# Query-norm sums gathered through a selector matmul, paired 32-row matmuls in the block inverse, and retuned stream pacing

A Trainium2 kernel in Tile, reviewed for correctness before it was run.

## The reference

~~~python
import math
import jax, jax.numpy as jnp
from jax import lax
import numpy as np
D_MODEL = 1024
BATCH = 1
SEQ = 2048
DEPTH = 2
N_MIXERS = 2
PLE_DIM = 256
EPS = 1e-6
NEG_INF = -1e30
H_A = 8
D_NOPE = 128
D_V = 128
D_CQ = 256
D_C = 256
H_I = 8
D_I = 128
TOPK_MAX = 256
Q_BLOCK = 128
N_BUCKETS = 32
MAX_DISTANCE = 128
A_WIDTH = H_A * D_V
A_IN = D_CQ + D_C + D_I + H_I + A_WIDTH
H_B = 8
D_K = 128
D_VB = 128
CONV_W = 4
CHUNK = 64
B_QKV = H_B * (2 * D_K + D_VB)
B_WIDTH = H_B * D_VB
B_IN = B_QKV + 2 * H_B + B_WIDTH
N_LAYERS_A = len(range(0, DEPTH, N_MIXERS))
N_LAYERS_B = len(range(1, DEPTH, N_MIXERS))
kernel_name = "hybrid_dsa_gated_deltanet_trunk"
def rms_norm(x, gain=None):
    xf = x.astype(jnp.float32)
    y = xf * lax.rsqrt(jnp.mean(xf * xf, axis=-1, keepdims=True) + EPS)
    if gain is not None:
        y = y * gain.astype(jnp.float32)
    return y.astype(x.dtype)
def l2_norm(x):
    return x * lax.rsqrt(jnp.sum(x * x, axis=-1, keepdims=True) + EPS)
def t5_bucket(rel):
    max_exact = N_BUCKETS // 2
    rel = jnp.maximum(rel, 0)
    rel_f = jnp.maximum(rel, 1).astype(jnp.float32)
    log_ratio = jnp.log(rel_f / max_exact) / math.log(MAX_DISTANCE / max_exact)
    large = max_exact + (log_ratio * (N_BUCKETS - max_exact)).astype(jnp.int32)
    large = jnp.minimum(large, N_BUCKETS - 1)
    return jnp.where(rel < max_exact, rel, large)
def causal_conv(x, conv_w):
    c = x.shape[-1]
    w = conv_w.shape[0]
    return lax.conv_general_dilated(
        x, conv_w[:, None, :].astype(x.dtype), window_strides=(1,), padding=[(w - 1, 0)],
        dimension_numbers=("NWC", "WIO", "NWC"), feature_group_count=c)
def sparse_latent_attention(q_lat, q_idx, w_idx, c_kv, k_idx, rel_bias, topk):
    b, s = q_lat.shape[0], q_lat.shape[1]
    nb = s // Q_BLOCK
    key_pos = jnp.arange(s, dtype=jnp.int32)
    def to_blocks(a):
        return jnp.moveaxis(a.reshape(b, nb, Q_BLOCK, *a.shape[2:]), 1, 0)
    def one_block(args):
        qb, qib, wb, start = args
        qpos = start + jnp.arange(Q_BLOCK, dtype=jnp.int32)
        idx_logits = jnp.einsum("bqhd,bsd->bqhs", qib, k_idx)
        score = jnp.einsum("bqhs,bqh->bqs", jax.nn.relu(idx_logits), wb).astype(jnp.float32)
        causal = key_pos[None, :] <= qpos[:, None]
        score = jnp.where(causal[None], score, NEG_INF)
        _, sel = lax.top_k(score, topk)
        valid = sel <= qpos[None, :, None]
        c_sel = jax.vmap(lambda c, i: c[i])(c_kv, sel)
        logits = jnp.einsum("bqhc,bqkc->bqhk", qb, c_sel).astype(jnp.float32)
        bias = rel_bias[t5_bucket(qpos[None, :, None] - sel)]
        logits = logits + jnp.moveaxis(bias, -1, 2).astype(jnp.float32)
        logits = jnp.where(valid[:, :, None, :], logits, NEG_INF)
        prob = jax.nn.softmax(logits, axis=-1).astype(c_sel.dtype)
        return jnp.einsum("bqhk,bqkc->bqhc", prob, c_sel)
    starts = jnp.arange(nb, dtype=jnp.int32) * Q_BLOCK
    out = lax.map(one_block, (to_blocks(q_lat), to_blocks(q_idx), to_blocks(w_idx), starts))
    return jnp.moveaxis(out, 0, 1).reshape(b, s, H_A, D_C)
def dsa_mixer(h, w_in, g_cq, w_uq, w_uk, g_q, g_kv, w_iq, w_uv, w_out, rel_bias):
    b, s, _ = h.shape
    proj = h @ w_in
    c_q, c_kv, k_idx, w_idx, z = jnp.split(
        proj, [D_CQ, D_CQ + D_C, D_CQ + D_C + D_I, D_CQ + D_C + D_I + H_I], axis=-1)
    c_q = rms_norm(c_q, g_cq)
    q_nope = jnp.einsum("bsc,chd->bshd", c_q, w_uq)
    q_lat = jnp.einsum("bshd,hdl->bshl", q_nope, w_uk)
    q_lat = rms_norm(q_lat, g_q) * (D_C ** -0.5)
    c_kv = rms_norm(c_kv, g_kv)
    q_idx = jnp.einsum("bsc,chd->bshd", c_q, w_iq) * (D_I ** -0.5)
    k_idx = rms_norm(k_idx)
    w_idx = w_idx * (H_I ** -0.5)
    topk = min(TOPK_MAX, s // 4)
    o_lat = sparse_latent_attention(q_lat, q_idx, w_idx, c_kv, k_idx, rel_bias, topk)
    o = jnp.einsum("bshl,hlv->bshv", o_lat, w_uv).reshape(b, s, A_WIDTH)
    return (o * jax.nn.silu(z)) @ w_out
def chunked_gated_delta_rule(q, k, v, g, beta):
    b, s, h, dk = q.shape
    dv = v.shape[-1]
    n = s // CHUNK
    def chunk4(a):
        return a.reshape(b, n, CHUNK, h, a.shape[-1]).transpose(0, 3, 1, 2, 4)
    qc, kc, vc = chunk4(q), chunk4(k), chunk4(v)
    gc = jnp.cumsum(g.reshape(b, n, CHUNK, h).transpose(0, 3, 1, 2), axis=-1)
    bc = beta.reshape(b, n, CHUNK, h).transpose(0, 3, 1, 2)
    t_idx = jnp.arange(CHUNK)
    incl = t_idx[:, None] >= t_idx[None, :]
    strict = t_idx[:, None] > t_idx[None, :]
    diff = gc[..., :, None] - gc[..., None, :]
    decay = jnp.where(incl, jnp.exp(jnp.where(incl, diff, 0.0)), 0.0)
    kb = kc * bc[..., None]
    lower = jnp.where(strict, jnp.einsum("bhntd,bhnjd->bhntj", kb, kc) * decay, 0.0)
    a_mat = lower + jnp.eye(CHUNK, dtype=jnp.float32)
    rhs = jnp.concatenate([vc * bc[..., None], kb * jnp.exp(gc)[..., None]], axis=-1)
    sol = lax.linalg.triangular_solve(a_mat, rhs, left_side=True, lower=True)
    u_pre, w_dec = sol[..., :dv], sol[..., dv:]
    aqk = jnp.where(incl, jnp.einsum("bhntd,bhnjd->bhntj", qc, kc) * decay, 0.0)
    q_dec = qc * jnp.exp(gc)[..., None]
    k_dec = kc * jnp.exp(gc[..., -1:] - gc)[..., None]
    c_dec = jnp.exp(gc[..., -1])
    def step(state, xs):
        u_p, w_d, a_qk, q_d, k_d, cd = xs
        u = u_p - jnp.einsum("bhck,bhkv->bhcv", w_d, state)
        o = jnp.einsum("bhck,bhkv->bhcv", q_d, state) + jnp.einsum("bhct,bhtv->bhcv", a_qk, u)
        state = state * cd[..., None, None] + jnp.einsum("bhck,bhcv->bhkv", k_d, u)
        return state, o
    xs = tuple(jnp.moveaxis(a, 2, 0) for a in (u_pre, w_dec, aqk, q_dec, k_dec, c_dec))
    state0 = jnp.zeros((b, h, dk, dv), jnp.float32)
    _, o = lax.scan(step, state0, xs)
    return o.transpose(1, 0, 3, 2, 4).reshape(b, s, h, dv)
def gdn_mixer(h, w_in, conv_w, a_log, dt_bias, g_o, w_out):
    b, s, _ = h.shape
    proj = h @ w_in
    qkv, beta_raw, a_raw, z = jnp.split(proj, [B_QKV, B_QKV + H_B, B_QKV + 2 * H_B], axis=-1)
    qkv = jax.nn.silu(causal_conv(qkv, conv_w))
    q, k, v = jnp.split(qkv, [H_B * D_K, 2 * H_B * D_K], axis=-1)
    q = l2_norm(q.reshape(b, s, H_B, D_K).astype(jnp.float32)) * (D_K ** -0.5)
    k = l2_norm(k.reshape(b, s, H_B, D_K).astype(jnp.float32))
    v = v.reshape(b, s, H_B, D_VB).astype(jnp.float32)
    beta = jax.nn.sigmoid(beta_raw.astype(jnp.float32))
    g = -jnp.exp(a_log.astype(jnp.float32)) * jax.nn.softplus(
        a_raw.astype(jnp.float32) + dt_bias.astype(jnp.float32))
    o = chunked_gated_delta_rule(q, k, v, g, beta).astype(h.dtype)
    o = rms_norm(o, g_o).reshape(b, s, B_WIDTH)
    return (o * jax.nn.silu(z)) @ w_out
def setup_inputs(seed: int = 0) -> dict:
    key = jax.random.key(seed)
    ks = jax.random.split(key, 24)
    f32 = jnp.float32
    def dense(k, shape, fan_in):
        return jax.random.normal(k, shape, f32) * (fan_in ** -0.5)
    def gain(k, shape):
        return 1.0 + 0.05 * jax.random.normal(k, shape, f32)
    dt = jnp.exp(jax.random.uniform(ks[17], (N_LAYERS_B, H_B), f32, math.log(1e-3), math.log(1e-1)))
    return {
        "x": jax.random.normal(ks[0], (BATCH, SEQ, D_MODEL), f32),
        "p": jax.random.normal(ks[1], (DEPTH, BATCH, SEQ, PLE_DIM), f32),
        "norm_w": gain(ks[2], (DEPTH, D_MODEL)),
        "a_w_in": dense(ks[3], (N_LAYERS_A, D_MODEL, A_IN), D_MODEL),
        "a_g_cq": gain(ks[4], (N_LAYERS_A, D_CQ)),
        "a_w_uq": dense(ks[5], (N_LAYERS_A, D_CQ, H_A, D_NOPE), D_CQ),
        "a_w_uk": dense(ks[6], (N_LAYERS_A, H_A, D_NOPE, D_C), D_NOPE),
        "a_g_q": gain(ks[7], (N_LAYERS_A, D_C)),
        "a_g_kv": gain(ks[8], (N_LAYERS_A, D_C)),
        "a_w_iq": dense(ks[9], (N_LAYERS_A, D_CQ, H_I, D_I), D_CQ),
        "a_w_uv": dense(ks[10], (N_LAYERS_A, H_A, D_C, D_V), D_C),
        "a_w_out": dense(ks[11], (N_LAYERS_A, A_WIDTH, D_MODEL), A_WIDTH),
        "rel_bias": 0.5 * jax.random.normal(ks[12], (N_BUCKETS, H_A), f32),
        "b_w_in": dense(ks[13], (N_LAYERS_B, D_MODEL, B_IN), D_MODEL),
        "b_conv_w": dense(ks[14], (N_LAYERS_B, CONV_W, B_QKV), CONV_W),
        "b_a_log": jnp.log(jax.random.uniform(ks[15], (N_LAYERS_B, H_B), f32, 1.0, 16.0)),
        "b_dt_bias": dt + jnp.log(-jnp.expm1(-dt)),
        "b_g_o": gain(ks[16], (N_LAYERS_B, D_VB)),
        "b_w_out": dense(ks[18], (N_LAYERS_B, B_WIDTH, D_MODEL), B_WIDTH),
        "ple_norm": gain(ks[19], (DEPTH, D_MODEL)),
        "ple_w_gate": dense(ks[20], (DEPTH, D_MODEL, D_MODEL), D_MODEL),
        "ple_w_proj": dense(ks[21], (DEPTH, PLE_DIM, D_MODEL), PLE_DIM),
    }
def reference(x, p, norm_w, a_w_in, a_g_cq, a_w_uq, a_w_uk, a_g_q, a_g_kv, a_w_iq, a_w_uv,
              a_w_out, rel_bias, b_w_in, b_conv_w, b_a_log, b_dt_bias, b_g_o, b_w_out,
              ple_norm, ple_w_gate, ple_w_proj):
    for i in range(DEPTH):
        h = rms_norm(x, norm_w[i])
        j = i // N_MIXERS
        if i % N_MIXERS == 0:
            y = dsa_mixer(h, a_w_in[j], a_g_cq[j], a_w_uq[j], a_w_uk[j], a_g_q[j], a_g_kv[j],
                          a_w_iq[j], a_w_uv[j], a_w_out[j], rel_bias)
        else:
            y = gdn_mixer(h, b_w_in[j], b_conv_w[j], b_a_log[j], b_dt_bias[j], b_g_o[j], b_w_out[j])
        x = x + y
        gate = jax.nn.sigmoid(rms_norm(x, ple_norm[i]) @ ple_w_gate[i])
        x = x + gate * (p[i] @ ple_w_proj[i])
    return x
_drawn_inputs = setup_inputs
def setup_inputs(seed=0):
    import zlib
    import numpy as np
    out = dict(_drawn_inputs(seed))
    spreads = {}
    factors = {'a_g_cq': 4.68,
     'a_g_q': 8.0,
     'a_g_kv': 8.0,
     'ple_norm': 33.745,
     'b_a_log': 4.634,
     'b_g_o': 8.0}
    for name, (base, spread) in spreads.items():
        noise = np.random.default_rng([zlib.crc32(name.encode()), seed]).standard_normal(out[name].shape)
        drawn = base * np.exp(spread * noise) if base else spread * noise
        out[name] = __import__('jax').numpy.asarray(drawn.astype(out[name].dtype))
    for name, factor in factors.items():
        out[name] = (out[name] * factor).astype(out[name].dtype)
    return out
~~~

## The kernel before

This version passed the check below.

Parts that the change does not touch are left out, as marked.

~~~python
import itertools
import math
from contextlib import ExitStack, contextmanager, nullcontext
import concourse.bass as bass
import concourse.tile as tile
from concourse import mybir
from concourse.masks import make_identity
from concourse._compat import with_exitstack
F32 = mybir.dt.float32
F32R = mybir.dt.float32r
BF16 = mybir.dt.bfloat16
I32 = mybir.dt.int32
AF = mybir.ActivationFunctionType
ALU = mybir.AluOpType
AX = mybir.AxisListType
PSUM = bass.MemoryType.PSUM
P = 128
S = 2048
D = 1024
KD = D // P
NB = S // P
SB = 512
NSB = S // SB
H = 8
NC = 8
W = NC * P
EPS = 1e-6
TOPK = 256
BIG = 1e30
PEN = 2.0 ** 100
FAR = 2.0 ** 110
@with_exitstack
def tile_trunk(ctx: ExitStack, tc: tile.TileContext, a: dict, out: bass.AP):
    nc = tc.nc
    cpool = ctx.enter_context(tc.tile_pool(name="const", bufs=1))
    dram = ctx.enter_context(tc.tile_pool(name="dr", bufs=1, space=bass.MemoryType.DRAM))
# ... lines 37 to 39 left out
    def scope(name, ps=False):
        nonlocal psum
        with ExitStack() as st:
            pools.append(st.enter_context(tc.tile_pool(name=name, bufs=1, reuse_waits="tile")))
            if ps:
                psum = st.enter_context(tc.tile_pool(name=name + "_ps", bufs=1, space=PSUM, reuse_waits="tile"))
            yield pools[-1]
            pools.pop()
    def T(tag, bufs, shape, name, dt=F32, where=None):
        return (where or pools[-1]).tile(shape, dt, tag=tag, bufs=bufs, name=name)
# ... lines 50 to 53 left out
    def ps(tag, bufs, name, cols=512):
        return psum.tile([P, cols], F32, tag=tag, bufs=bufs, name=name)
# ... lines 56 to 68 left out
    def mm3_step(dst, ah, al, bh, bl, first, last):
        nc.tensor.matmul(dst, ah, bh, start=first, stop=False)
        nc.tensor.matmul(dst, ah, bl, start=False, stop=False)
        nc.tensor.matmul(dst, al, bh, start=False, stop=last)
    def mm3(dst, pairs):
        n = len(pairs)
        for i, p in enumerate(pairs):
# ... lines 76 to 106 left out
    cq_d = dram.tile([NSB, P, 2, 2, SB], F32, name="cq_d")
    ckv_d = dram.tile([NSB, P, 2, 2, SB], F32, name="ckv_d")
    pen_d = dram.tile([NB, P, S], BF16, name="pen_d")
    zT_d = dram.tile([H, P, S], F32, name="zT_d")
    q_d = dram.tile([H, NSB, P, SB], F32, name="q_d")
    k_d = dram.tile([H, P, S], F32, name="k_d")
    v_d = dram.tile([H, P, S], F32, name="v_d")
    yT_d = [dram.tile([P, H, S], F32, name=f"yT{i}_d") for i in range(2)]
    rb_d = dram.tile([H, 24 * 384], F32, name="rb_d")
    lt_d = [dram.tile([NC, 4, 32, 32], F32, name=f"lt{i}_d") for i in range(16)]
    iv_d = [dram.tile([P, 256], F32, name=f"iv{i}_d") for i in range(16)]
    gc_d = [dram.tile([NC, H, P], F32, name=f"gc{i}_d") for i in range(2)]
    hT_d = dram.tile([NSB, P, KD, 2, SB], F32, name="hT_d")
    wo_d = dram.tile([H, P, 2, D], F32, name="wo_d")
    x2_d = dram.tile([S, D], F32, name="x2_d")
    x3_d = dram.tile([S, D], F32, name="x3_d")
# ... lines 123 to 130 left out
    COLS = [0, 128, 512, 256, 384] + [648 + c * P for c in range(H)]
# ... lines 132 to 197 left out
    def latents(sb, kidx, wi_all):
# ... lines 199 to 213 left out
        def norm(cs, n, gains, outs, name):
            crs, sq = [], None
            for c in cs:
                ck = chunk(hT, weights(c), f"{name}_{c}")
                while True:
                    try:
                        next(ck)
# ... lines 221 to 224 left out
                cr, sq1 = T("cr", 3, [P, SB], f"{name}cr{c}"), T("sq", 2, [P, SB], f"{name}sq{c}")
                nc.scalar.activation(cr, pp, AF.Copy)
                if sq is None:
                    nc.gpsimd.tensor_tensor(sq1, cr, cr, ALU.mult)
# ... lines 229 to 233 left out
            def steps():
                yield
                pn = ps("pp", 4, f"{name}ss")
                for b in range(4):
                    nc.tensor.matmul(pn[:, b:b + 1], sq[:, b * P:(b + 1) * P], ones[:, 0:1], start=True, stop=True)
                r = rstd(pn[:, 0:4], 1.0 / n, 4, f"{name}r")
                yield
                pb = ps("pp", 4, f"{name}pb")
                for b in range(4):
                    nc.tensor.transpose(pb[:, b * P:(b + 1) * P], r[:, b:b + 1].to_broadcast([P, P]), ident)
                for i, (cr, g) in enumerate(zip(crs, gains)):
                    nc.vector.tensor_tensor(cr, pb, cr, ALU.mult)
                    if isinstance(outs, list):
# ... lines 247 to 252 left out
        def between(stream, steps):
            n = 0
            while True:
                try:
                    v = next(stream)
# ... lines 258 to 271 left out
        nc.sync.dma_start(cq_d[sb], f32(cq))
        if sb + 1 < NSB or GROUPS[0][0] != sb:
            st1.pop(("cq", sb))
        next(s2)
# ... lines 276 to 284 left out
        wT = T("wT", 1, [16, SB], f"wT{sb}")
        nc.scalar.activation(wT, pw[:16], AF.Copy, scale=(8.0 ** -0.5) * (128.0 ** -0.5))
        next(s, None)
        yield at()
        pw = ps("pp", 4, f"pwt{sb}")
        for b in range(4):
            nc.tensor.transpose(pw[:, b * 16:b * 16 + 16], wT[:, b * P:(b + 1) * P], ident[:16, :16])
        wt = T("wt", 1, [P, 4, 16], f"wt{sb}")
        nc.scalar.activation(wt, pw[:, 0:64].rearrange("p (b n) -> p b n", b=4), AF.Copy)
        nc.vector.tensor_tensor(wi_all[:, sb], wt[:, :, 0:8], wt[:, :, 8:16], ALU.add)
        for _ in s:
            pass
    def gates_z(sb):
# ... lines 298 to 305 left out
        order = [(c, kh, x) for c in heads for kh in range(2) for x in range(2)]
        ws = {n: st1["wz", c, kh, x] for n, (c, kh, x) in enumerate(order) if ("wz", c, kh, x) in st1}
        for key in [k for k in st1 if k[0] == "wz"]:
            st1.pop(key)
# ... lines 310 to 313 left out
        n = 0
        for i, c in enumerate(heads):
            pz = [ps("pp", 4, f"pz{sb}_{c + x}") for x in range(2)]
            for kh in range(2):
# ... lines 318 to 323 left out
                for k in range(4):
                    yield (2 * i + kh + k / 4) / H
                    for x in range(2):
                        h = hT[kh * 4 + k]
                        mm3_step(pz[x], w[x][:, 0, k], w[x][:, 1, k], h[:, 0], h[:, 1],
                                 kh == 0 and k == 0, kh == 1 and k == 3)
            for x in range(2):
                z = T("o", 2, [P, SB], f"z{sb}_{c + x}")
                nc.scalar.activation(z, pz[x], AF.Silu)
                nc.sync.dma_start(zT_d[c + x, :, sb * SB:(sb + 1) * SB], z)
    def index(sb, kidx, wi_all, score, keys):
        if ("cq", sb) not in st1:
            st1["cq", sb] = T("wB", 2, [P, 2, 2, SB], f"cq{sb}", F32R, where=pre)
            nc.sync.dma_start(f32(st1["cq", sb]), cq_d[sb])
        cq = st1["cq", sb]
        if "qi" not in st1:
            st1["qi"] = T("wB", 2, [P, 2, 2, SB], "qi", F32R, where=pre)
        blocks = [b for b in range(4) if sb * 4 + b >= 2]
        per = sum(sb * 4 + b + 1 for b in blocks) * 0.1775 + 1.0468
        total = per * H
        qs = {}
        def query(h):
            raw = T("wiqr", 1, [P, 2, P], f"wiq_raw{sb}_{h}", where=keys)
            nc.sync.dma_start(raw, a["a_w_iq"][:, h * P:(h + 1) * P].rearrange("(k p) n -> p k n", p=P))
            wq = T("wiq", 2, [P, 2, 2, P], f"wiq{sb}_{h}", F32R, where=keys)
            split_sb(raw, wq[:, 0], wq[:, 1])
            pq = ps("pp", 4, f"qi{sb}_{h}")
            mm3(pq, [(wq[:, 0, k], wq[:, 1, k], cq[:, 0, k], cq[:, 1, k]) for k in range(2)])
            q2 = st1["qi"][:, h % 2]
            split(pq, q2[:, 0], q2[:, 1])
            qs[h] = q2
        query(0)
        at = 1.0468
        for h in range(H):
            for x, b in enumerate(blocks):
                i = sb * 4 + b
                n = (i + 1) * P
                ts_ = slice(b * P, (b + 1) * P)
                w = wi_all[:, sb, b, h:h + 1]
                for s0 in range(0, n, 1024):
                    yield at / total
                    sc = score[i]
                    s1 = min(n, s0 + 1024)
                    at += (s1 - s0) / P * 0.1775
                    pl = ps("il", 2, f"il{sb}_{b}_{h}_{s0}", 1024)
                    rl = T("rl", 3, [P, 1024], f"rl{sb}_{b}_{h}_{s0}")
                    for c0 in range(s0, s1, 512):
                        c1 = min(s1, c0 + 512)
                        mm3(pl[:, c0 - s0:c1 - s0],
                            [(qs[h][:, 0, ts_], qs[h][:, 1, ts_], kidx[0][:, c0:c1], kidx[1][:, c0:c1])])
                    nc.scalar.activation(rl[:, :s1 - s0], pl[:, :s1 - s0], AF.Relu)
                    if h == 0:
                        d0 = n - P if s1 == n else s1
                        if d0 > s0:
                            nc.vector.tensor_scalar(sc[:, s0:d0], rl[:, :d0 - s0], w, 1.0, ALU.mult, ALU.mult)
                        if s1 == n:
                            nc.vector.scalar_tensor_tensor(sc[:, d0:n], rl[:, d0 - s0:n - s0], w, cmask, ALU.mult, ALU.add)
                    else:
                        nc.vector.scalar_tensor_tensor(sc[:, s0:s1], rl[:, :s1 - s0], w, sc[:, s0:s1],
                                                       ALU.mult, ALU.add)
                if x == 0 and h + 1 < H:
                    query(h + 1)
# ... lines 386 to 399 left out
    LAGQ = 2
    def proj_q():
        cqs = [latent(cq_d, 0)]
        ws, Gs = {}, {}
        def ahead(h):
            if h < H:
                raw = T("raw", 3, [P, 2, 2, P], f"wuqr{h}", where=pre)
                for x, key in enumerate(("a_w_uq", "a_w_ukT")):
                    nc.sync.dma_start(raw[:, x], a[key][:, h * P:(h + 1) * P].rearrange("(k p) n -> p k n", p=P))
                ws[h] = T("w", 4, [P, 3, 2, P], f"wuq{h}", F32R)
                split_sb(raw[:, 0], ws[h][:, 0], ws[h][:, 1])
                Gs[h] = raw[:, 1]
        def gram(h):
            raw = Gs[h]
            pg = ps("pp", 4, f"pG{h}")
            for k in range(2):
                nc.tensor.matmul(pg[:, :P], raw[:, k], raw[:, k], start=(k == 0), stop=(k == 1))
            Gs[h] = ws[h][:, 2]
            split(pg[:, :P], Gs[h][:, 0], Gs[h][:, 1])
        ahead(0)
        gram(0)
        psc = T("psc", 1, [P, H, NB], "psc")
        psq = ps("pp", 4, "psq")
        late, sums = [], []
        def add():
            m, qg = sums.pop(0)
            for b in range(4):
                nc.tensor.matmul(psq[:, m * 4 + b:m * 4 + b + 1], qg[:, b * P:(b + 1) * P], ones[:, 0:1],
                                 start=True, stop=True)
        for n in range(H * NSB + LAGQ):
            h, sb = n // NSB, n % NSB
            at = n / (H * NSB + LAGQ)
            yield at
            if h < H:
                if sb == 0 and h + 1 < H:
                    ahead(h + 1)
                if sb == 2 and h + 1 < H:
                    gram(h + 1)
                if h == 0 and sb + 1 < NSB:
                    cqs.append(latent(cq_d, sb + 1))
                w, cq = ws[h], cqs[sb]
                pq = ps("pp", 4, f"pq{h}_{sb}")
                mm3(pq, [(w[:, 0, k], w[:, 1, k], cq[:, 0, k], cq[:, 1, k]) for k in range(2)])
                q2 = T("w", 4, [P, 2, SB], f"q2{h}_{sb}", F32R)
                qf = T("raw", 3, [P, SB], f"qf{h}_{sb}", where=pre)
                nc.scalar.activation(qf, pq, AF.Copy)
                split_sb(qf, q2[:, 0], q2[:, 1])
                nc.sync.dma_start(q_d[h, sb], qf)
                late.append((n, q2, qf))
            if sums:
                add()
            if n >= LAGQ:
                yield at + 0.0179
                m, lq, lf = late.pop(0)
                G = Gs[m // NSB]
                pg = ps("pp", 4, f"pgq{m}")
                mm3(pg, [(G[:, 0], G[:, 1], lq[:, 0], lq[:, 1])])
                qg = T("o", 2, [P, SB], f"qg{m}")
                nc.vector.tensor_tensor(qg, pg, lf, ALU.mult)
                sums.append((m, qg))
                if m == H * NSB - 1:
                    add()
        flat = psc.rearrange("p h b -> p (h b)")
        nc.vector.tensor_scalar(flat, psq[:, :H * NB], 0.0, EPS * 256.0, ALU.max, ALU.add)
        nc.scalar.activation(qinv, psc, AF.Sqrt)
        nc.scalar.activation(small[:, 1:2], qinv[:, 0, 0:1], AF.Exp, scale=-1.0)
        nc.vector.reciprocal(qscale, qinv)
    def proj_k():
        cs = [T("c8", 4, [P, 2, 2, SB], "ckv0", F32R)]
        def weights(j):
            return head_weights(a["a_w_ukT"], f"wk{j}", j * 256, 256, g_q)
        ws = {0: weights(0)}
        st1["ckv"] = cs
        nc.sync.dma_start(f32(cs[0]), ckv_d[0])
        for j in range(4):
            for sb in range(NSB):
                if sb == 0 and j + 1 < 4:
                    ws[j + 1] = weights(j + 1)
                if j == 0 and sb + 1 < NSB:
                    cs.append(latent(ckv_d, sb + 1))
                w, ckv = ws[j], cs[sb]
                for x in range(2):
                    yield (j * NSB + sb + 0.5 * x) / (4 * NSB)
                    h, cols = j * 2 + x, slice(x * P, (x + 1) * P)
                    pk = ps("pp", 4, f"pk{h}_{sb}")
                    mm3(pk, [(w[:, 0, k, cols], w[:, 1, k, cols], ckv[:, 0, k], ckv[:, 1, k]) for k in range(2)])
                    if x == 0:
                        t = T("w", 4, [P, 2, SB], f"k{h}_{sb}")
                    nc.scalar.activation(t[:, x], pk, AF.Copy)
                nc.sync.dma_start(k_d[j * 2:j * 2 + 2, :, sb * SB:(sb + 1) * SB].rearrange("h p n -> p h n"), t)
    def raw_v(j):
# ... lines 491 to 497 left out
    def v_block(sb, j, x, w, ckv, pv, t):
        for b in range(2):
            ts_ = slice((x * 2 + b) * P, (x * 2 + b + 1) * P)
            mm3(pv[:, b * 256:(b + 1) * 256],
                [(ckv[:, 0, k, ts_], ckv[:, 1, k, ts_], w[:, 0, k], w[:, 1, k]) for k in range(2)])
        nc.scalar.activation(t, pv.rearrange("p (b h v) -> p h b v", b=2, h=2), AF.Copy)
        nc.sync.dma_start(v_d[j * 2:j * 2 + 2, :, (sb * 4 + x * 2) * P:(sb * 4 + x * 2 + 2) * P]
                            .rearrange("h p n -> p h n"), t.rearrange("p h b v -> p h (b v)"))
# ... lines 506 to 512 left out
    def proj_v():
        ws, cs = [], [st1["cv"]]
        for j in range(4):
            if j % 2 == 0:
                t = T("pr", PRL, [P, 2, 2, 2, 256], f"wv{j}", F32R)
            ws.append(v_weights(j, t[:, j % 2]))
        for sb in range(VB, NSB):
            if sb + 1 < NSB:
                cs.append(T("pr", PRL, [P, 2, 2, SB], f"cv{sb + 1}", F32R))
                nc.sync.dma_start(f32(cs[-1]), ckv_d[sb + 1])
            for j in range(4):
                for x in range(2):
                    yield ((sb - VB) * 4 + j + 0.5 * x) / (4 * (NSB - VB))
                    v_block(sb, j, x, ws[j], cs[sb - VB], ps("pt", 3, f"pv{j}_{sb}_{x}"),
                            T("pl" if x else "ph", 2 + AHEAD, [P, 2, 2, P], f"v{j}_{sb}_{x}"))
    def phase1():
        with scope("keys", True) as keys:
            kidx = T("kidx_h", 1, [P, S], "kidx_h", F32R), T("kidx_l", 1, [P, S], "kidx_l", F32R)
            wi_all = T("wi", 1, [P, NSB, 4, 8], "wi")
            st1["early"] = True
            with scope("latents"):
                st1["gain"] = T("gain", 1, [P, D], "gain")
# ... lines 535 to 541 left out
                split_sb(raw, st1["widx"][:, :, 0:8], st1["widx"][:, :, 8:16])
                for sb in range(NSB):
                    if sb == 2:
                        near_bias()
                    weave(latents(sb, kidx, wi_all), *([enter(sb + 1)] if sb + 1 < NSB else []))
                    st1.pop(("hT", sb), None)
                score = {}
# ... lines 549 to 551 left out
            with scope("scores") as base:
                flags = T("flags", 1, [P, NB], "flags")
                nc.vector.memset(flags, 0.0)
                for i in range(2, NB):
                    score[i] = T(f"sc{i}", 1, [P, (i + 1) * P], f"score{i}")
                index_at, topk_at, total = PLAN
                def placed(stream, t0, t1):
                    yield t0 - 0.1
                    for f in inside(base, stream):
                        yield t0 + f * (t1 - t0)
                def rest():
# ... lines 563 to 565 left out
                    while t < total:
                        t += 1
                        done += 1 - sum(w / (b - a_) for sb, w in work.items() for a_, b in [index_at[sb]] if a_ < t <= b)
                        place.append((t, done))
                    def when(w):
# ... lines 571 to 573 left out
                        return place[0][0]
                    parts = [([gates_z(sb) for sb in range(NSB)], 42.1489), ([proj_q()], WQ),
                             ([proj_k(), *([proj_v1()] if VB else [])], WK)]
                    parts = [parts["zqk".index(c)] for c in RO]
                    whole = sum(len(g) * w for g, w in parts)
                    w0 = 0
                    with scope("rest"):
                        for gens, w in parts:
                            for g in gens:
                                for f in g:
                                    yield max(when(w0 + f * w), 6 if g is gens[0] and w0 == 0 else 0)
                                w0 += w
                order = [sb for g in GROUPS for sb in g]
# ... lines 587 to 592 left out
                pf = ps("pp", 4, "pf")
                nc.tensor.matmul(pf[:1, :NB], ones[:, 0:1], flags, start=True, stop=True)
                count = T("count", 1, [1, 2], "count", I32)
                total = T("total", 1, [1, 1], "total")
                nc.vector.tensor_reduce(total, pf[:1, :NB], AX.X, ALU.add)
                nc.vector.tensor_copy(count[:, 0:1], total)
                missed = nc.values_load(count[0:1, 0:1], min_val=0, max_val=P * NB)
# ... lines 600 to 613 left out
    STEPS = 12
    UP = 2.0 ** 27
# ... lines 616 to 711 left out
    def topk_general(sb, score):
# ... lines 713 to 723 left out
        X, XT = t_("X", I32), t_("XT", I32)
# ... lines 725 to 767 left out
        yield from select(sb, blocks, score, tb.bitcast(F32), at)
    def select(sb, blocks, score, ntf, at):
        gl, ng, need = (sm([P, len(blocks)], f"{x}{sb}", tag="tk_" + x, bufs=2) for x in ("gl", "ng", "need"))
        for j, i in enumerate(blocks):
# ... lines 772 to 797 left out
    PRL, PRS, AHEAD = 4, 4, 2
# ... lines 799 to 809 left out
    def phase2():
# ... lines 811 to 847 left out
        def logits(h, g):
# ... lines 849 to 858 left out
            for i in (2 * g, 2 * g + 1):
# ... lines 860 to 883 left out
                nc.vector.tensor_scalar(nm, mx[:, nseg - 1:nseg], sc, -1.0, ALU.mult, ALU.mult)
                def soft(s0, n=n, i=i, pr=pr, nm=nm, sc=sc):
                    x, s1 = s0 // 1024, min(n, s0 + 1024)
                    nc.scalar.activation(pr[:, s0:s1], pr[:, s0:s1], AF.Exp, bias=nm, scale=sc,
# ... lines 888 to 904 left out
        def mult(h, g, j0, ph, pl):
            V = [v.rearrange("p (b n) -> p b n", n=P) for v in kv[h, 1]]
# ... lines 907 to 919 left out
        def finish(h, g):
# ... lines 921 to 932 left out
            nc.sync.dma_start(yT_d[0][:, h, 2 * g * P:(2 * g + 2) * P], y)
        def penalties(rows):
            for i in rows:
                off = P * i * (i + 1) // 2
# ... lines 937 to 1024 left out
    EARLY = 6
# ... lines 1026 to 1044 left out
    def mix(i, early={}):
        w = {r: T(f"w{r}", 1, [P, 2, D], f"wm{i}_{r}", F32R) for r in range(8, 18)}
        def weights(rows, src, gain=None):
            for k, r in enumerate(rows):
                raw = T("raw", 3, [P, D], f"wr{i}_{r}", where=pre)
# ... lines 1050 to 1215 left out
    VT, RA, RB = 0.3282, 0.31, 0.0127
    AC, AD, LV = 0.0, 0.11, 0.8179
    FX = 0.0107
    def phase4():
# ... lines 1220 to 1300 left out
        def project(j):
# ... lines 1302 to 1312 left out
            for i, name in enumerate("kqzv"):
# ... lines 1314 to 1320 left out
                for sb in range(2):
# ... lines 1322 to 1357 left out
                    nc.gpsimd.tensor_copy(xb[:, 0:3], halo[:, ci])
                    nc.scalar.activation(xb[:, 3:], pp, AF.Copy)
                    nc.scalar.activation(y[:, ss_], pp, AF.Copy, scale=conv_w[:, ci, 3:4])
                    nc.gpsimd.tensor_copy(halo[:, ci], xb[:, SB:SB + 3])
                    later.extend((j, f) for f in conv(y[:, ss_], xb, conv_w[:, ci]))
# ... lines 1363 to 1371 left out
        def transposes(src):
            return lambda d, c: nc.tensor.transpose(d, src[:, ch(c)] if len(src.shape) == 2 else src[:, c], ident)
        def prod(l, r):
            f = lambda t, c: t[:, ch(c)] if len(t.shape) == 2 else t[:, c]
            return lambda d, c: nc.tensor.matmul(d, f(l, c), f(r, c), start=True, stop=True)
        def within(j):
            half, h = j // H, j % H
# ... lines 1379 to 1382 left out
            LT = T("LT", 1, [P, NC, P], f"LT{j}")
            ss, rs = sm([P, 2, NC], f"ss{j}"), sm([P, 2, NC], f"rs{j}", tag="rs", bufs=2)
            sk, nk = ss[:, 0], rs[:, 0]
            def k_sink(pp, cs):
                nc.scalar.activation(LT[:, cs], pp, AF.Square)
                nc.scalar.activation(kt[:, cs], pp, AF.Copy)
                nc.vector.tensor_reduce(sk[:, cs], LT[:, cs], AX.X, ALU.add)
            yield from by4(f"pkt{j}", transposes(kT), k_sink, 0.0, 0.0297)
            cj = sm([P, NC], f"cj{j}", tag="cj", bufs=2)
            nc.vector.tensor_scalar(sk, sk, EPS, None, ALU.add)
            nc.vector.reciprocal(cj, sk)
            nc.vector.tensor_tensor(cj, cj, bt[:, :, h], ALU.mult)
# ... lines 1395 to 1405 left out
            def l_sink(pp, cs):
                for i in range(4):
                    c = cs.start + i
                    nc.vector.scalar_tensor_tensor(LT[:, c], pp[:, i], ncj[:, c:c + 1], dT[:, c, :P], ALU.mult, ALU.mult)
            yield from by4(f"pkk{j}", prod(kT, kT), l_sink, 0.065, 0.0105)
            if j - 2 in ended:
# ... lines 1412 to 1419 left out
            for b in range(4):
                r = slice(b * 32, (b + 1) * 32)
                nc.sync.dma_start(lt[:, b].rearrange("c j t -> j c t"), LT[r, :, r])
            flat = blk.rearrange("p j t -> p (j t)")
            nc.sync.dma_start(flat[0:32], bass.AP(lt.tensor, lt.offset, [[1024, 32], [1, 1024]]))
            inv = T("inv", 1, [P, 8, 32], f"inv{j}")
            tmp = T("tmp", 1, [P, 512], f"tmp{j}")
# ... lines 1427 to 1429 left out
            with behind("ACT"):
                nc.scalar.activation(flat[32:64], flat[0:32], AF.Copy)
            for g in (2, 3):
                nc.gpsimd.tensor_copy(flat[g * 32:(g + 1) * 32], flat[0:32])
            yield RA
            low = sm([P, 16], f"low{j}", tag="low", bufs=1)
            pair = tmp.rearrange("p (j t) -> p j t", j=32)
            with behind("DVE"):
                nc.vector.tensor_copy(low, flat[:, 1:1024:66])
                nc.vector.memset(flat[:, 1:1024:66], 0.0)
                nc.vector.memset(flat[:, 32:1024:66], 0.0)
                nc.vector.memset(flat[:, 0:1024:33], 1.0)
                nc.vector.tensor_tensor(pair, blk[:, :, 0::2], low.unsqueeze(1).to_broadcast([P, 32, 16]), ALU.mult)
                nc.vector.tensor_tensor(blk[:, :, 1::2], blk[:, :, 1::2], pair, ALU.add)
# ... lines 1444 to 1447 left out
                    nc.vector.tensor_tensor(w, inv[:, :m_, :n].unsqueeze(2).to_broadcast([P, m_, 2, n]),
                                            blk[:, :n, t:n].rearrange("p i t -> p t i").unsqueeze(1)
                                            .to_broadcast([P, m_, 2, n]), ALU.mult)
                    nc.vector.tensor_reduce(inv[:, :m_, t:n], w, AX.X, ALU.add)
                yield RA + t * RB
            U = Us[j % 2]
            Uc, Tc = T("Uc", 1, [P, NC, 32], f"Uc{j}"), T("Tc", 1, [P, NC, 32], f"Tc{j}")
            for g in range(4):
                nc.sync.dma_start(bass.AP(iv.tensor, iv.offset + g * 32, [[1024, 32], [128, 8], [1, 32]]), inv[g * 32:(g + 1) * 32])
            nc.sync.dma_start(Uc, bass.AP(iv.tensor, iv.offset, [[32, P], [4096, NC], [1, 32]]))
            yield LV - 0.0263
            with behind("DVE"):
                nc.vector.transpose(Tc.rearrange("p c t -> p (c t)"), Uc.rearrange("p c t -> p (c t)"))
            for b in range(4):
                r = slice(b * 32, (b + 1) * 32)
                nc.gpsimd.tensor_copy(U[r, :, r], Uc[r])
            X = T("tmp", 1, [P, NC, 32], f"X{j}_0")
            q = [slice(b * 32, (b + 1) * 32) for b in range(4)]
            for p in range(2):
                e, o = q[2 * p], q[2 * p + 1]
                yield LV + p * 0.0501
                px = ps("g", 3, f"px{j}_0{p}")
                for c in range(NC):
                    nc.tensor.matmul(px[o, c * 32:(c + 1) * 32], LT[e, c, o], Tc[e, c], start=True, stop=True)
                nc.scalar.activation(X[o].rearrange("p c n -> p (c n)"), px[o, :NC * 32], AF.Copy)
            nc.vector.tensor_copy(T64[q[0], :, 0:32], Tc[q[0]])
            nc.vector.tensor_copy(T64[q[1], :, 32:64], Tc[q[1]])
            for p in range(2):
                e, o = q[2 * p], q[2 * p + 1]
                yield LV + 0.0686 + p * 0.027
                pd = ps("g", 3, f"pd{j}_{p}")
                for c in range(NC):
                    nc.tensor.matmul(pd[e, c * 32:(c + 1) * 32], X[o, c], Uc[o, c], start=True, stop=True)
                nc.scalar.activation(U[e, :, o], pd[e, :NC * 32].rearrange("p (c n) -> p c n", c=NC), AF.Copy)
                if p == 0:
                    nc.vector.transpose(T64[o, :, 0:32], pd[e, :NC * 32].rearrange("p (c n) -> p c n", c=NC))
            lo, hi = slice(0, 64), slice(64, P)
            yield LV + 0.123
            px, X = ps("g", 3, f"px{j}_1"), T("blk", 1, [P, NC, 64], f"X{j}_1")
            for c in range(NC):
                nc.tensor.matmul(px[hi, c * 64:(c + 1) * 64], LT[lo, c, hi], T64[:, c], start=True, stop=True)
            nc.scalar.activation(X[hi].rearrange("p c n -> p (c n)"), px[hi], AF.Copy)
            yield LV + 0.1961
            pu = ps("g", 3, f"pd{j}_2")
            for c in range(NC):
                nc.tensor.matmul(pu[lo, c * 64:(c + 1) * 64], X[hi, c], U[hi, c, hi], start=True, stop=True)
            nc.scalar.activation(U[lo, :, hi], pu[lo].rearrange("p (c n) -> p c n", c=NC), AF.Copy)
            m.update(U=U, cj=cj, cd=cd)
        def beside(j):
            m = made[j]
            yield 0.086
            kT, qT, vT, kt, nk, dT = (m[x] for x in "k q v kt nk dT".split())
            aq = T("aq", 2, [P, NC, P], f"aq{j}")
            sq = sm([P, NC], f"sq{j}", tag="sq", bufs=3)
            def s_sink(pp, cs):
                for i in range(4):
                    c = cs.start + i
                    nc.scalar.activation(aq[:, c], pp[:, i], AF.Square, accum_out=sq[:, c:c + 1])
            yield from by4(f"pqs{j}", transposes(qT), s_sink, 0.1, 0.1)
            nc.vector.tensor_scalar(sq, sq, EPS, EPS * P, ALU.add, ALU.mult)
            def q_sink(pp, cs):
                nc.vector.tensor_tensor(aq[:, cs], pp, dT[:, cs, :P], ALU.mult)
# ... lines 1510 to 1514 left out
            def v_sink(pp, cs):
                for i in range(4):
                    c = cs.start + i
                    nc.scalar.activation(vt[:, c], pp[:, i], AF.Copy, scale=nk[:, c:c + 1])
            yield VT
            while later and later[0][0] <= j:
# ... lines 1521 to 1523 left out
        def across(j):
# ... lines 1525 to 1530 left out
            for c in range(NC):
# ... lines 1532 to 1537 left out
                else:
                    p1 = ps("r", 3, f"pks{j}_{c}")
                    nc.tensor.matmul(p1[:, 0:P], kT[:, ch(c)], St, start=True, stop=True)
                    nc.tensor.matmul(p1[:, P:2 * P], qT[:, ch(c)], St, start=True, stop=True)
                    last["DVE"] = nc.vector.scalar_tensor_tensor(y, p1[:, 0:P], neg[:, c, h:h + 1], vt[:, c], ALU.mult,
                                                                 ALU.add).ins
                    qs = T("gy", 6, [P, P], f"qs{j}_{c}")
                    nc.scalar.activation(qs, p1[:, P:2 * P], AF.Copy, scale=eg[:, c, h:h + 1])
                yield t0 + 0.0249 + {2: 0.0243, 3: 0.0243, 4: 0.0243, 5: 0.0243, 6: 0.0243, 7: 0.0243}.get(c, 0)
                p2 = ps("r", 3, f"pu{j}_{c}")
                nc.tensor.matmul(p2[:, 0:P], U[:, c], y, start=True, stop=True)
                uu = T("gy", 6, [P, P], f"uu{j}_{c}")
                last["ACT"] = nc.scalar.activation(uu, p2[:, 0:P], AF.Copy, scale=cj[:, c:c + 1]).ins
                yield t0 + 0.0918 + {3: 0.025, 6: -0.0015, 7: 0.0056}.get(c, 0)
                p3 = ps("r", 3, f"po{j}_{c}")
                nc.tensor.matmul(p3[:, 0:P], kt[:, c], uu, start=True, stop=True)
                nc.tensor.matmul(p3[:, P:2 * P], aq[:, c], uu, start=True, stop=True)
                last["DVE"] = nc.vector.scalar_tensor_tensor(St, St, cd[:, c:c + 1], p3[:, 0:P], ALU.mult, ALU.add).ins
                if first:
# ... lines 1557 to 1582 left out
            yield from by4(f"pot{j}", transposes(o), o_sink, at + 0.0643, -0.004)
            nc.sync.dma_start(yT_d[1][:, h, half * W:(half + 1) * W], z)
        def ahead(part):
            n = (3, EARLY - 3)[part]
            for x in range(n):
                b = len(early)
                at = -0.0288 + x * 0.2702 if part == 0 else x / n
                yield at
                y = load_y(1, b)
                xt = T("raw", 3, [P, D], f"xe{b}", where=pre)
                nc.sync.dma_start(xt, x2_d[b * P:(b + 1) * P, :])
                for c in range(2):
                    cs = slice(c * 512, (c + 1) * 512)
                    pp = ps("pa", 2, f"poe{b}_{c}")
                    for k in range(KD):
                        t = wo[1][k // 4][:, k % 4, :, cs]
                        mm3_step(pp, y[:, 0, k], y[:, 1, k], t[:, 0], t[:, 1], k == 0, k == KD - 1)
                        if k % 2:
                            yield at + (c * 4 + k // 2 + 1) / 9 * (0.3 if part == 0 else 1.3319 / n)
                    nc.vector.tensor_tensor(xt[:, cs], pp, xt[:, cs], ALU.add)
                junk = T("xb", 3, [P, D], f"xesq{b}", BF16)
                early[b] = ssx[:, b:b + 1]
                nc.scalar.activation(junk, xt, AF.Square, accum_out=early[b])
                nc.sync.dma_start(x3_d[b * P:(b + 1) * P, :], xt)
        def weights_ahead(j):
            for x in range(2):
                yield 0.7839 + x / 2
                wout(1, (j - n + 4) * 2 + x)
        n = 2 * H
        for j in range(n + 2):
            o_ = [gated(j - 3, 0.1)] if 3 <= j <= n else []
            if j == n + 1:
                o_ = [gated(n - 2, 0.0419, True)]
            a_ = [across(j - 2)] if j >= 2 else []
            if j == n + 1:
                a_ = [itertools.chain(a_[0], gated(n - 1, 0.97, True))]
            if n - 4 <= j < n:
                o_.append(weights_ahead(j))
            weave(*a_, *o_, *([within(j - 1), beside(j - 1)] if 1 <= j <= n else []),
                  project(j) if j < n else ahead(j - n))
    GROUPS = ((3,), (2,), (1,), (0,))
    WORK = {3: 100, 2: 72, 1: 46, 0: 8}
    GI = 1
    F1 = 3
    MP = 1.3291
    VB = 3
    RO = 'zkq'
    WQ = 90.0
    WK = 42.5799
    VS, VL, V0, V1 = (40.0, 38.6473, 38.628, 20)
    PLAN = ({3: (0, 120), 2: (120, 256), 1: (284, 400), 0: (418, 470)}, {3: (122, 300), 2: (295, 411), 1: (417, 496), 0: (477, 534)}, 518)
    pre = ctx.enter_context(tc.tile_pool(name="pre", bufs=1))
    phase1()
    with scope("trunk") as trunk:
        ssx, ss2, r2, _ = (T(x, 1, [P, NB], x) for x in ("ssx", "ss2", "r2", "r3"))
        wba = T("wba", 1, [P, KD, 32], "wba", F32R)
        with scope("attention", True):
            phase2()
        with scope("mix0", True):
            mix(0)
        with scope("delta", True):
            phase4()
        with scope("mix1", True):
            mix(1, early)
def _layout(inputs):
    import numpy as np
    c = np.ascontiguousarray
    g = {k: np.asarray(v) for k, v in inputs.items()}
    r = {}
# ... lines 1652 to 1683 left out
def kernel(**inputs):
# ... lines 1685 to 1691 left out
    for name, arr in _layout(inputs).items():
        arrays[f"in_{name}_dram"] = arr
        args[name] = nc.dram_tensor(f"in_{name}_dram", arr.shape, _mybir.dt.from_np(arr.dtype), kind="ExternalInput").ap()
    out = nc.dram_tensor("out_0_dram", (S, D), _mybir.dt.float32, kind="ExternalOutput").ap()
# ... lines 1696 to 1700 left out
~~~

## The change

The query-norm sums in `proj_q` used the data as the stationary operand with a single moving column. They now use a narrow selector `pick` as the stationary operand, so each matmul streams 128 columns into one row of a 32-row PSUM quadrant, and one transpose at the end restores the token-major layout. In `within`, the two independent 32-row products of each merge step are issued alternately into two PSUM banks so that their row groups can overlap on the PE. Several pacing constants and two windows of `PLAN` are adjusted to suit the new costs.

~~~diff
--- before.py
+++ after.py
@@ -338,9 +338,9 @@
         cq = st1["cq", sb]
         if "qi" not in st1:
             st1["qi"] = T("wB", 2, [P, 2, 2, SB], "qi", F32R, where=pre)
         blocks = [b for b in range(4) if sb * 4 + b >= 2]
-        per = sum(sb * 4 + b + 1 for b in blocks) * 0.1775 + 1.0468
+        per = sum(sb * 4 + b + 1 for b in blocks) * 0.1774 + 1.0468
         total = per * H
         qs = {}
         def query(h):
             raw = T("wiqr", 1, [P, 2, P], f"wiq_raw{sb}_{h}", where=keys)
@@ -363,9 +363,9 @@
                 for s0 in range(0, n, 1024):
                     yield at / total
                     sc = score[i]
                     s1 = min(n, s0 + 1024)
-                    at += (s1 - s0) / P * 0.1775
+                    at += (s1 - s0) / P * 0.1774
                     pl = ps("il", 2, f"il{sb}_{b}_{h}_{s0}", 1024)
                     rl = T("rl", 3, [P, 1024], f"rl{sb}_{b}_{h}_{s0}")
                     for c0 in range(s0, s1, 512):
                         c1 = min(s1, c0 + 512)
@@ -420,13 +420,16 @@
         gram(0)
         psc = T("psc", 1, [P, H, NB], "psc")
         psq = ps("pp", 4, "psq")
         late, sums = [], []
+        pick = T("pick", 1, [P, 64], "pick")
+        nc.gpsimd.memset(pick, 0.0)
+        nc.gpsimd.memset(pick[:, 31:32], 1.0)
         def add():
             m, qg = sums.pop(0)
             for b in range(4):
-                nc.tensor.matmul(psq[:, m * 4 + b:m * 4 + b + 1], qg[:, b * P:(b + 1) * P], ones[:, 0:1],
-                                 start=True, stop=True)
+                nc.tensor.matmul(psq[b * 32:(b + 1) * 32, :P], pick[:, 31 - m:63 - m], qg[:, b * P:(b + 1) * P],
+                                 start=(m == 0), stop=(m == H * NSB - 1))
         for n in range(H * NSB + LAGQ):
             h, sb = n // NSB, n % NSB
             at = n / (H * NSB + LAGQ)
             yield at
@@ -459,9 +462,14 @@
                 sums.append((m, qg))
                 if m == H * NSB - 1:
                     add()
         flat = psc.rearrange("p h b -> p (h b)")
-        nc.vector.tensor_scalar(flat, psq[:, :H * NB], 0.0, EPS * 256.0, ALU.max, ALU.add)
+        rows = T("o", 2, [P, P], "rows")
+        nc.scalar.activation(rows, psq[:, :P], AF.Copy)
+        pc = ps("pp", 4, "psc")
+        nc.tensor.transpose(pc[:, :P], rows, ident)
+        nc.vector.tensor_scalar(psc.rearrange("p h (s b) -> p b (h s)", b=4),
+                                pc[:, :P].rearrange("p (b n) -> p b n", b=4), 0.0, EPS * 256.0, ALU.max, ALU.add)
         nc.scalar.activation(qinv, psc, AF.Sqrt)
         nc.scalar.activation(small[:, 1:2], qinv[:, 0, 0:1], AF.Exp, scale=-1.0)
         nc.vector.reciprocal(qscale, qinv)
     def proj_k():
@@ -1462,33 +1470,33 @@
                 r = slice(b * 32, (b + 1) * 32)
                 nc.gpsimd.tensor_copy(U[r, :, r], Uc[r])
             X = T("tmp", 1, [P, NC, 32], f"X{j}_0")
             q = [slice(b * 32, (b + 1) * 32) for b in range(4)]
-            for p in range(2):
-                e, o = q[2 * p], q[2 * p + 1]
-                yield LV + p * 0.0501
-                px = ps("g", 3, f"px{j}_0{p}")
-                for c in range(NC):
-                    nc.tensor.matmul(px[o, c * 32:(c + 1) * 32], LT[e, c, o], Tc[e, c], start=True, stop=True)
-                nc.scalar.activation(X[o].rearrange("p c n -> p (c n)"), px[o, :NC * 32], AF.Copy)
+            pairs = [(q[0], q[1]), (q[2], q[3])]
+            yield LV
+            px = [ps("g", 3, f"px{j}_0{p}") for p in range(2)]
+            for c in range(NC):
+                for p, (e, o) in enumerate(pairs):
+                    nc.tensor.matmul(px[p][o, c * 32:(c + 1) * 32], LT[e, c, o], Tc[e, c], start=True, stop=True)
+            for p, (e, o) in enumerate(pairs):
+                nc.scalar.activation(X[o].rearrange("p c n -> p (c n)"), px[p][o, :NC * 32], AF.Copy)
             nc.vector.tensor_copy(T64[q[0], :, 0:32], Tc[q[0]])
             nc.vector.tensor_copy(T64[q[1], :, 32:64], Tc[q[1]])
-            for p in range(2):
-                e, o = q[2 * p], q[2 * p + 1]
-                yield LV + 0.0686 + p * 0.027
-                pd = ps("g", 3, f"pd{j}_{p}")
-                for c in range(NC):
-                    nc.tensor.matmul(pd[e, c * 32:(c + 1) * 32], X[o, c], Uc[o, c], start=True, stop=True)
-                nc.scalar.activation(U[e, :, o], pd[e, :NC * 32].rearrange("p (c n) -> p c n", c=NC), AF.Copy)
-                if p == 0:
-                    nc.vector.transpose(T64[o, :, 0:32], pd[e, :NC * 32].rearrange("p (c n) -> p c n", c=NC))
+            yield LV + 0.0686
+            pd = [ps("g", 3, f"pd{j}_0{p}") for p in range(2)]
+            for c in range(NC):
+                for p, (e, o) in enumerate(pairs):
+                    nc.tensor.matmul(pd[p][e, c * 32:(c + 1) * 32], X[o, c], Uc[o, c], start=True, stop=True)
+            for p, (e, o) in enumerate(pairs):
+                nc.scalar.activation(U[e, :, o], pd[p][e, :NC * 32].rearrange("p (c n) -> p c n", c=NC), AF.Copy)
+            nc.vector.transpose(T64[q[1], :, 0:32], pd[0][q[0], :NC * 32].rearrange("p (c n) -> p c n", c=NC))
             lo, hi = slice(0, 64), slice(64, P)
             yield LV + 0.123
             px, X = ps("g", 3, f"px{j}_1"), T("blk", 1, [P, NC, 64], f"X{j}_1")
             for c in range(NC):
                 nc.tensor.matmul(px[hi, c * 64:(c + 1) * 64], LT[lo, c, hi], T64[:, c], start=True, stop=True)
             nc.scalar.activation(X[hi].rearrange("p c n -> p (c n)"), px[hi], AF.Copy)
-            yield LV + 0.1961
+            yield LV + 0.2231
             pu = ps("g", 3, f"pd{j}_2")
             for c in range(NC):
                 nc.tensor.matmul(pu[lo, c * 64:(c + 1) * 64], X[hi, c], U[hi, c, hi], start=True, stop=True)
             nc.scalar.activation(U[lo, :, hi], pu[lo].rearrange("p (c n) -> p c n", c=NC), AF.Copy)
@@ -1597,9 +1605,9 @@
                     for k in range(KD):
                         t = wo[1][k // 4][:, k % 4, :, cs]
                         mm3_step(pp, y[:, 0, k], y[:, 1, k], t[:, 0], t[:, 1], k == 0, k == KD - 1)
                         if k % 2:
-                            yield at + (c * 4 + k // 2 + 1) / 9 * (0.3 if part == 0 else 1.3319 / n)
+                            yield at + (c * 4 + k // 2 + 1) / 9 * (0.3 if part == 0 else 1.1559 / n)
                     nc.vector.tensor_tensor(xt[:, cs], pp, xt[:, cs], ALU.add)
                 junk = T("xb", 3, [P, D], f"xesq{b}", BF16)
                 early[b] = ssx[:, b:b + 1]
                 nc.scalar.activation(junk, xt, AF.Square, accum_out=early[b])
@@ -1629,9 +1637,9 @@
     RO = 'zkq'
     WQ = 90.0
     WK = 42.5799
     VS, VL, V0, V1 = (40.0, 38.6473, 38.628, 20)
-    PLAN = ({3: (0, 120), 2: (120, 256), 1: (284, 400), 0: (418, 470)}, {3: (122, 300), 2: (295, 411), 1: (417, 496), 0: (477, 534)}, 518)
+    PLAN = ({3: (0, 120), 2: (120, 256), 1: (284, 400), 0: (418, 470)}, {3: (122, 300), 2: (295, 411), 1: (417, 499), 0: (487, 534)}, 518)
     pre = ctx.enter_context(tc.tile_pool(name="pre", bufs=1))
     phase1()
     with scope("trunk") as trunk:
         ssx, ss2, r2, _ = (T(x, 1, [P, NB], x) for x in ("ssx", "ss2", "r2", "r3"))
~~~

## The check

The check is the build for the chip, then a run in the instruction-level simulator with its race detector on. The run must end, and the outputs must be finite and agree with the reference within bounds. The ways it can end:

A. it passes
B. a data race: two accesses to the same memory (SBUF, PSUM or DRAM) that nothing orders, a PSUM bank conflict among them
C. a semaphore race: a wait that different increments can meet, or an increment or clear that is not ordered with a wait and can change what the wait sees
D. deadlock or hang: instructions wait on each other for ever, whether the build finds the cycle, the simulator stops, or the run times out
E. NaN or inf turns up in an output or on the way
F. wrong values: finite, but they differ from the reference by more than the check allows
G. a read of memory that was never written or still holds another tile's data, or an access out of bounds
H. the build refuses the kernel: no space, an operand or instruction that the hardware rules do not allow, or a check of the builder such as low-precision accumulation
I. the chip stops the program with an error

## The review, before the run

**Selector arithmetic.** `pick` is zero except column 31. The slice `pick[:, 31 - m:63 - m]` has 32 columns, and its column r is one only when r = m. For m = 0..31 the bounds run from 31:63 to 0:32, inside 64 columns. Both memsets cover `pick` before use, and Tile orders them. Row `b*32 + m` of `psq` therefore receives the channel sum of `qg` for block b, and the other rows receive +0.

**Accumulation group in `psq`.** This is the riskiest change, because four groups stay open in one bank for about 30 trips.
- `start=(m == 0)` fires once per b, on partitions `b*32:(b+1)*32`. The Trainium skill's "PSUM — Partial Sum Buffer" page says a start clears bits over the bank times only the quadrants written. The start for b=1 therefore leaves b=0 intact.
- No other matmul goes to that bank, since `psq` keeps its `pp` slot until it is read.
- Count of adds: m=0 is appended at n=2 and added at n=3. At n=33, m=30 is added, m=31 is appended and the explicit `add()` runs. That makes 32 adds, with the stop on the last.
- All 128 rows and 128 columns are written before `nc.scalar.activation(rows, psq[:, :P], AF.Copy)`, so nothing unwritten is read.
- A 32-wide output at partition 96 already existed in `px[o, ...]` with `o = q[3]`.

**Layout after the transpose.** `pc[t, b*32 + m]` holds m = h*4 + sb. The output view `"p h (s b) -> p b (h s)"` has strides h=16, s=4, b=1. Merging (h s) is legal because 16 = 4·4, so the element lands at m*4 + b, exactly the old column. Shapes are [P,4,32] on both sides. The transpose is fp32 throughout, and the instruction has one PSUM input.

**Slots in `proj_q`.** `pc` needs one of four `pp` slots; `psq` holds another only until the copy into `rows` has read it. Its producer `rows` depends only on earlier work. `rows` takes an `o` slot, freed once the add for m=30 has read its `qg`. No cycle exists. The SBUF pool grows by 256 bytes per partition for `pick`. Free space cannot be read from the visible code, so this is a small build risk. `pc` and the SBUF tile `psc` share the name "psc", but they have different pools and tags.

**Paired matmuls in `within`.**
- `px[0]` and `px[1]` are full 2 KiB tiles, so they occupy different banks. The products use rows 0–31 into partitions 32–63 and rows 64–95 into 96–127. The same skill page forbids different row tiles in one bank at once; here the banks differ. The `pd` pair is the mirror case and is also safe.
- Tag `g` has three slots, and two are now taken at once. Allocation, both sets of matmuls and the reads sit between two yields with no other `g` tile between. The second tile may wait for an older tile, whose readers do not depend on these products.
- `px_1` depends on `T64`, hence on `pd[0]`. It can use the third slot or a freed one.
- Each bank's 256 columns are fully written on the quadrant that is read. `X[o]` is written for both odd quadrants before `pd` reads it.
- `nc.vector.transpose(T64[q[1], :, 0:32], pd[0][q[0], ...])` is the same operation as the old p == 0 branch, only later. The copies into `U` are unchanged.
- `U` is double-buffered through `Us[j % 2]`, and `across(j)` runs in the next weave.

**Pacing.** `LV + 0.2231` is 1.041. Existing streams already yield above 1, as in `0.7839 + x / 2`. The index weights change in both `per` and `at`, so the fraction stays consistent. Top-k for group 0 starts at 487, after its index ends at 470. It overlaps group 1 for 12 steps, where it was 19 before. The `ahead` change moves only trace positions, and its blocks 3–5 need only the finished first half of `yT_d[1]`.

**Numerics.** The factors are exact ones and zeros in fp32. Only summation details of a softmax scale can change, and top-k selection does not use it.

The place that deserves least trust is the four-quadrant accumulation in `psq`, followed by the added SBUF.

Chances: A 0.87, B 0.02, C 0.01, D 0.03, E 0.01, F 0.02, G 0.01, H 0.03, I 0.00.

Forecast: A.

## The result

The version passed the check. It also gave the right result on a Trainium2 chip.

## Which parts matter

Each of these was run through the same check:

- the change without its part at lines 427 to 428 (from `nc.tensor.matmul(psq[:, m * 4 + b:m * 4 + b + 1], qg[:, b * P:(b + 1) `) of the kernel before: passed the check
- the change without its part at lines 463 to 1483 (from `nc.vector.tensor_scalar(flat, psq[:, :H * NB], 0.0, EPS * 256.0, ALU.m`) of the kernel before: passed the check

## Why

**The four open groups in `psq`.** The old `add()` wrote each column once with `start=True, stop=True`, so nothing accumulated. The new one keeps four sums open in one bank over 32 calls, with `start=(m == 0)` and the output `psq[b * 32:(b + 1) * 32, :P]`. The Trainium skill's "PSUM — Partial Sum Buffer" page says a start clears the written-bits of the whole bank, but only on the 32-partition quadrants written. Each b owns exactly one quadrant, so the start for b=1 leaves b=0's bits alone.

A small slip would have been to place the four blocks side by side in columns of one quadrant with the same flags. The starts for b=1, 2 and 3 would then clear the bits of the blocks before them. On the chip, at m=1, blocks 0 to 2 would overwrite row 0 with zero, and their m=0 sums would be lost. The scale there would become 1/sqrt(256·1e-6) = 62.5. This variant was not run.

**The selector.** Column r of `pick[:, 31 - m:63 - m]` is pick column 31 - m + r, which is one only at r = m. The other 31 rows of that quadrant receive exact zeros. A one set at column 32 instead of 31 would shift the sums for m = 0 to 30 by one row and drop those for m = 31.

**The read of `psq`.** The last call, at m = 31, closes the groups. `nc.scalar.activation(rows, psq[:, :P], AF.Copy)` is traced after it, so Tile makes the copy wait. All 128 rows and 128 columns have been written by then.

**The layout.** After the transpose, `pc[t, b*32 + m]` goes to psc column m*4 + b, which is the column the old code wrote.

The two runs with a part left out bear on this, though not as support. Without the part at 427 to 428, the old `add()` leaves sums at [token, m*4 + b] and the new read transposes them. Without the part from 463, the new `add()` leaves sums at [b*32 + m, token] and the old read takes them untransposed. By this arithmetic, both versions give nearly every query another query's sum. Both passed the check.

So the check did not tell a permuted query scale from the right one, and its pass does not prove the layout. The arithmetic above does.

The likely reason is that all sums stay positive and of similar size. The printed lines apply `sc` both to the maximum (`nc.vector.tensor_scalar(nm, mx[:, nseg - 1:nseg], sc, -1.0, ...)`) and to the exponent (`AF.Exp, bias=nm, scale=sc`). If `sc` comes from `qscale`, a wrong but positive one rescales the exponent, which stays at or below zero as long as `mx` holds the row maximum, so the exponential does not overflow. The line that sets `sc` is not visible, the bounds are unknown and the sums were not measured, so this stays an inference.

**The paired products in `within`.** `px[0]` and `px[1]` are each 512 fp32 columns, one bank apiece, as are `pd[0]` and `pd[1]`. The alternating matmuls use different row groups of the PE and land in different banks. Putting both products in one bank would have let different row tiles access one bank at the same time, which the same page quotes AWS as ruling out; this was not run.

Tag `g` has three slots. A pair holds two until its ScalarE copies, and for `pd[0]` the DVE transpose as well, have read it. Those readers follow in the same stretch between yields and wait on nothing that needs a later `g` tile. The build and the run both ended, so no slot deadlock exists and `pick` fits.

The run without the part from 463 to 1483 also covers the old serial form of these products, by its line range. It passed, so the pairing is not needed for correctness.

**Not settled.** Whether the paired matmuls overlap, or whether any of the change saves time, is not shown. The pacing constants were not varied separately.

## On a chip

The version also gave the right result on a Trainium2 chip. A simulator pass alone leaves open whether the bits really clear per bank and quadrant, and whether concurrent row groups collide in PSUM; the first is measured on trn2 by the Trainium skill's "PSUM — Partial Sum Buffer" page, and the second is avoided here by the separate banks visible in the code.

## The review in hindsight

The forecast was right. The deciding step was the count on `psq`: 32 adds, one start and one stop per quadrant, and "The start for b=1 therefore leaves b=0 intact". The layout step, "the element lands at m*4 + b, exactly the old column", was worked out from the strides and still stands as the main evidence for the values.

One real gap remains. The review closed the value risk without asking how much a wrong scale would move the output. Both left-out runs mix one layout with the other and still pass, so the check is weak at this very place. The review's remark that only a softmax scale is touched pointed that way, but it was used to speak of rounding and not of what the check can see.

The SBUF doubt about `pick` was fairly marked as unreadable from the visible code, and the build settled it.

## What to carry to other kernels

When several accumulation groups, each with its own start, are open at once in a PSUM bank, check that each one's start clears only its own 32-partition quadrants, then count starts, adds and stops. When a change transposes an intermediate, follow one element from writer to reader by its indices. A pass may not prove the layout: here two versions whose writer and reader disagreed also passed, so a value that only scales a softmax deserves its own comparison.
